# A change to a kernel

A Trainium2 kernel in Tile. Each change is traced through the code before it is run; then its result is given, and at the end why.

## The inputs

From the reference program:

~~~python
D_MODEL = 2048
BATCH = 1
SEQ = 256
DEPTH = 1
SSM_WIDTH = D_MODEL // 2
SSM_GROUP = 16
SSM_GROUPS = SSM_WIDTH // SSM_GROUP
SSM_STATE = 64
DT_MIN = 0.001
DT_MAX = 0.1
ATTN_HEADS = 8
HEAD_DIM = 128
ATTN_WIDTH = ATTN_HEADS * HEAD_DIM
MOBA_BLOCK = 256
MOBA_TOPK = 3
Q_BLOCK = 128
REL_BUCKETS = 32
REL_MAX_DIST = 128
D_FF = 4 * D_MODEL
N_MOD = 6
EPS = 1e-6
NEG_INF = -1e30
IN_WIDTH = SSM_WIDTH + 3 * ATTN_WIDTH + 2 * D_MODEL
kernel_name = "hybrid_s5_moba_gated_block"
_drawn_inputs = setup_inputs
def setup_inputs(seed: int = 0) -> dict:
    key = jax.random.key(seed)
    ks = jax.random.split(key, 24)
    f32 = jnp.float32
    nrm = lambda k, shape, s: jax.random.normal(k, shape, f32) * s
    n_idx = jnp.arange(SSM_STATE, dtype=f32)
    a_re = -0.5 + nrm(ks[4], (DEPTH, SSM_GROUPS, SSM_STATE), 0.01)
    a_im = math.pi * n_idx + nrm(ks[5], (DEPTH, SSM_GROUPS, SSM_STATE), 0.01)
    log_dt = jax.random.uniform(ks[6], (DEPTH, SSM_GROUPS), f32,
                                math.log(DT_MIN), math.log(DT_MAX))
    return {
        "x": nrm(ks[0], (BATCH, SEQ, D_MODEL), 1.0),
        "c": nrm(ks[1], (BATCH, D_MODEL), 1.0),
        "rel_bias": nrm(ks[2], (REL_BUCKETS, ATTN_HEADS), 0.5),
        "w_ada": nrm(ks[3], (DEPTH, D_MODEL, N_MOD * D_MODEL), 0.5 * D_MODEL ** -0.5),
        "b_ada": nrm(ks[7], (DEPTH, N_MOD * D_MODEL), 0.02),
        "norm_mix_g": 1.0 + nrm(ks[8], (DEPTH, D_MODEL), 0.02),
        "w_in": nrm(ks[9], (DEPTH, D_MODEL, IN_WIDTH), D_MODEL ** -0.5),
        "ssm_a_re": a_re,
        "ssm_a_im": a_im,
        "ssm_log_dt": log_dt,
        "ssm_b_re": nrm(ks[10], (DEPTH, SSM_GROUPS, SSM_STATE, SSM_GROUP), (2 * SSM_GROUP) ** -0.5),
        "ssm_b_im": nrm(ks[11], (DEPTH, SSM_GROUPS, SSM_STATE, SSM_GROUP), (2 * SSM_GROUP) ** -0.5),
        "ssm_c_re": nrm(ks[12], (DEPTH, SSM_GROUPS, SSM_GROUP, SSM_STATE), (2 * SSM_STATE) ** -0.5),
        "ssm_c_im": nrm(ks[13], (DEPTH, SSM_GROUPS, SSM_GROUP, SSM_STATE), (2 * SSM_STATE) ** -0.5),
        "ssm_d": nrm(ks[14], (DEPTH, SSM_WIDTH), 1.0),
        "w_glu": nrm(ks[15], (DEPTH, SSM_WIDTH, SSM_WIDTH), SSM_WIDTH ** -0.5),
        "b_glu": nrm(ks[16], (DEPTH, SSM_WIDTH), 0.02),
        "w_proj_ssm": nrm(ks[17], (DEPTH, SSM_WIDTH, D_MODEL), SSM_WIDTH ** -0.5),
        "w_proj_attn": nrm(ks[18], (DEPTH, ATTN_WIDTH, D_MODEL), ATTN_WIDTH ** -0.5),
        "w_out": nrm(ks[19], (DEPTH, D_MODEL, D_MODEL), D_MODEL ** -0.5),
        "norm_mlp_g": 1.0 + nrm(ks[20], (DEPTH, D_MODEL), 0.02),
        "w_ff1": nrm(ks[21], (DEPTH, D_MODEL, D_FF), D_MODEL ** -0.5),
        "w_ff2": nrm(ks[22], (DEPTH, D_FF, D_MODEL), D_FF ** -0.5),
        "norm_final_g": 1.0 + nrm(ks[23], (D_MODEL,), 0.02),
    }
def setup_inputs(seed=0):
    import zlib
    import numpy as np
    out = dict(_drawn_inputs(seed))
    spreads = {}
    factors = {'rel_bias': 3.412,
     'norm_mix_g': 8.0,
     'ssm_a_re': 64.0,
     'ssm_a_im': 64.0,
     'ssm_log_dt': 64.0,
     'ssm_b_re': 64.0,
     'ssm_b_im': 64.0,
     'ssm_c_re': 64.0,
     'ssm_c_im': 64.0,
     'w_glu': 2.732,
     'b_glu': 64.0,
     'norm_mlp_g': 6.184,
     'norm_final_g': 8.323}
    for name, (base, spread) in spreads.items():
        noise = np.random.default_rng([zlib.crc32(name.encode()), seed]).standard_normal(out[name].shape)
        drawn = base * np.exp(spread * noise) if base else spread * noise
        out[name] = __import__('jax').numpy.asarray(drawn.astype(out[name].dtype))
    for name, factor in factors.items():
        out[name] = (out[name] * factor).astype(out[name].dtype)
    return out
~~~

## The kernel

This version passes the check below. Parts that the changes do not touch are left out, as marked.

~~~python
import math
from contextlib import ExitStack, nullcontext
import numpy as np
import concourse.bacc as bacc
import concourse.bass as bass
import concourse.tile as tile
from concourse import mybir
from concourse.bass_utils import run_bass_kernel_spmd as _run
from concourse.masks import make_identity
F32 = mybir.dt.float32
F32R = mybir.dt.float32r
I32 = mybir.dt.int32
# ... lines 13 to 15 left out
P = 128
S = 256
D = 2048
KT = D // P
# ... lines 20 to 29 left out
PI2 = float(np.float32(np.round((2 * math.pi - PI1) * 2.0 ** 20) / 2.0 ** 20))
PI3 = 2 * math.pi - PI1 - PI2
SIN2PI = 2.0 * math.pi * (1.0 - 2.0 ** -21)
GELU_A = math.sqrt(0.044715)
GELU_B = math.sqrt(2.0 / math.pi)
VL = 383
# ... lines 36 to 49 stand in the diff
RS2 = .8
SEGS = ((2, 0, 2), (3, 0, 4), (4, 0, 4), (0, 2, 6), (1, 2, 6), (2, 2, 8), (3, 4, 8), (4, 4, 10), (0, 6, 10),
        (1, 6, 12), (2, 8, 12), (3, 8, 14), (4, 10, 16), (3, 14, 16), (0, 10, 16), (1, 12, 16), (2, 12, 16))
XP = ((0, 4), (4, 8), (8, 12), (12, 14), (14, 16))
RAT = 1.5
RSS = .43
# ... lines 56 to 59 left out
NB = 10
# ... lines 61 to 69 left out
class Kern:
    def __init__(self, ctx, tc, a, out):
        self.tc, self.nc, self.a, self.out = tc, tc.nc, a, out
        e = ctx.enter_context
        self.cp = e(tc.tile_pool(name="cp", bufs=1))
        self.big = e(tc.tile_pool(name="big", bufs=1))
        self.wp = e(tc.tile_pool(name="wp", bufs=3))
        self.ps = e(tc.tile_pool(name="ps", bufs=1, space=bass.MemoryType.PSUM))
        self.dr = e(tc.tile_pool(name="dr", bufs=1, space=bass.MemoryType.DRAM))
        self.lanes = {}
        self.early = True
        self.sown = self.seed = None
        self.pool8 = None
        self.last = self.gate = self.hgate = self.agate = None
        self.gates = []
        self.done = []
    def hot(self):
        return self.tc.high_priority(offset=HOT)
    def bank(self, name):
        return self.ps.tile([P, 512], F32, name=name, tag="mm", bufs=5)
    def four(self, name):
        if self.pool8 is None:
            return [self.bank(f"{name}{b}") for b in range(4)]
        self.pool8 = not self.pool8
        n = 1 if self.pool8 else 4
        return [(self.bank if b >= 4 - n else self.aux)(f"{name}{b}") for b in range(4)]
    def aux(self, name):
        return self.ps.tile([P, 512], F32, name=name, tag="ax", bufs=3)
    def tmp(self, name):
        return self.bank(name) if self.early else self.aux(name)
    def slot(self, tag, shape, dt=F32, name=None):
        return self.big.tile(shape, dt, name=name or tag, tag=tag, bufs=1)
    def a2(self, name):
        self.ahl = self.slot("AHL", [P, KT, 2, S], F32R, name=name)
        self.ah, self.al = self.ahl[:, :, 0, :], self.ahl[:, :, 1, :]
    def after(self, ins=None):
        return self.tc.issue_after(ins.ins) if ins else nullcontext()
    def pin(self, ins):
        return self.tc.keep_in_program_order(ins)
    def lane(self, name, jobs, rate, credit=0.0):
        self.lanes[name] = [list(jobs), rate, credit]
    def step(self):
        for ln in self.lanes.values():
            ln[2] = min(ln[2] + ln[1], 3.0)
            while ln[0] and ln[2] >= 1.0:
                ln[2] -= 1.0
                ln[0].pop(0)()
    def flush(self, *names):
        for n in names or list(self.lanes):
            while self.lanes[n][0]:
                self.lanes[n][0].pop(0)()
    def load(self, src, kt, c0):
        w = self.wp.tile([P, 1024], F32, name="wraw", tag="wraw", bufs=7)
        with self.after(self.last if self.early else None):
            self.last = self.nc.sync.dma_start(w, src[kt * P:(kt + 1) * P, c0:c0 + 1024])
        return w
    def split(self, hi, lo, src):
        with self.after(self.hgate):
            h = self.nc.scalar.copy(hi, src)
        with self.after(self.gate):
            s = self.nc.vector.tensor_sub(lo, src, hi.bitcast(F32))
# ... lines 131 to 137 stand in the diff
                if homes and n in homes:
                    hi, lo = homes[n]()
                else:
                    hi = self.wp.tile([P, 1024], F32R, name="whi", tag="whi", bufs=4)
                    lo = self.wp.tile([P, 1024], F32R, name="wlo", tag="wlo", bufs=4)
                self.gate, self.hgate = self.gates.pop(0) if self.gates else (None, None)
                self.split(hi, lo, w)
                self.gate = self.hgate = None
            yield kt, hi, lo
            self.step()
    def seeded(self, name, seeds):
        if self.sown:
            banks, self.sown = self.sown, None
            return banks
        banks = self.four(name)
        for bank, (old, view) in zip(banks, seeds or ()):
            with self.hot():
                self.seed = self.nc.scalar.copy(view(bank), old)
        return banks
    def tile_t(self, banks, hi, lo, xh, xl, first, last, turn=None, blks=range(8)):
        nc = self.nc
        for blk in blks:
            o = banks[blk // 2][:, (blk % 2) * S:(blk % 2 + 1) * S]
            c = slice(blk * P, (blk + 1) * P)
            with self.after(turn):
                nc.tensor.matmul(o, hi[:, c], xh, start=first and blk % 2 == 0, stop=False, skip_group_check=True)
            nc.tensor.matmul(o, hi[:, c], xl, start=False, stop=False, skip_group_check=True)
            self.mm = nc.tensor.matmul(o, lo[:, c], xh, start=False, stop=last, skip_group_check=True)
    def gemm_t(self, src, kts, c0, xh, xl, koff=0, mid=None, seeds=None, pre=None):
        banks = self.seeded("pt", seeds)
        n = len(kts)
        for i, (kt, hi, lo) in enumerate(self.stream(src, kts, c0)):
            turn = pre(kt) if pre else None
            if mid and i == n // 2:
                mid()
            self.tile_t(banks, hi, lo, xh[:, kt - koff, :], xl[:, kt - koff, :], not seeds and i == 0, i == n - 1, turn)
        return banks
    def gemm_2(self, src, kts, c0s, xh, xl, pre):
        banks = [[self.bank(f"pt{b}") for b in range(4)], [self.aux(f"pu{b}") for b in range(3)]]
        for i, (kt, hi, lo) in enumerate(self.stream(src, kts, c0s)):
            x, y, last = xh[:, kt, :], xl[:, kt, :], i >= 2 * len(kts) - 2
            self.tile_t(banks[i % 2], hi, lo, x, y, i < 2, last, blks=range(6 if i == 1 else 8))
            if i == 0:
                mm = self.mm
            if i == 1:
                pre((mm, self.mm))
                banks[1].append(self.bank("pu3"))
                self.tile_t(banks[1], hi, lo, x, y, True, last, blks=range(6, 8), turn=self.mm)
        return banks
    def stream2(self, src, kts, c0):
        for k0 in kts[::2]:
            with self.tc.high_priority(offset=OFF):
                w = self.wp.tile([P, 1024], F32, name="wraw", tag="wraw", bufs=7)
                self.last = self.nc.sync.dma_start(
                    w.rearrange("p (k n) -> p k n", k=2),
                    src[k0 * P:(k0 + 2) * P, c0:c0 + 512].rearrange("(k p) n -> p k n", p=P))
                hi = self.wp.tile([P, 1024], F32R, name="whi", tag="whi", bufs=4)
                lo = self.wp.tile([P, 1024], F32R, name="wlo", tag="wlo", bufs=4)
                self.gate, self.hgate = self.gates.pop(0) if self.gates else (None, None)
                self.split(hi, lo, w)
                self.gate = self.hgate = None
            yield k0, hi, lo
            self.step()
    def gemm_w(self, src, kts, c0, x2):
        nc = self.nc
        banks = self.four("pw")
        n = len(kts) // 2
        for i, (k0, hi, lo) in enumerate(self.stream2(src, kts, c0)):
            for b in range(4):
                c = [slice(k * 512 + b * P, k * 512 + (b + 1) * P) for k in range(2)]
                for k in range(2):
                    nc.tensor.matmul(banks[b], hi[:, c[k]], x2[:, k0 + k].rearrange("p h s -> p (h s)"),
                                     start=i + k == 0, stop=False, skip_group_check=True)
                for k in range(2):
                    self.mm = nc.tensor.matmul(banks[b][:, 0:S], lo[:, c[k]], x2[:, k0 + k, 0, :], start=False,
                                               stop=i == n - 1 and k == 1, skip_group_check=True)
        return banks
    def homes(self, at, tags):
# ... lines 216 to 226 left out
    def gemm_h(self, src, kts, c0, xh, xl, homes, tail, side=3, turns=((), ())):
        nc = self.nc
        banks = [self.bank(f"pn{b}") for b in range(4)]
        n = len(kts)
        def dot(t, s, i, kt, hi, lo):
            at = [z for j, z in turns[t] if i >= j][-1:]
            o, tk, c = banks[t * 2 + s], slice(t * P, (t + 1) * P), slice(s * 512, (s + 1) * 512)
            with self.after(self.turned[at[0]] if at else last):
                nc.tensor.matmul(o, xh[:, kt, tk], hi[:, c], start=i == 0, stop=False)
            nc.tensor.matmul(o, xl[:, kt, tk], hi[:, c], start=False, stop=False)
            self.mm = nc.tensor.matmul(o, xh[:, kt, tk], lo[:, c], start=False, stop=i == n - 1)
        held, last = [], None
        for i, unit in enumerate(self.stream(src, kts, c0, homes)):
            if i == n - tail - 2:
                self.lanes["ada"][1] = 0.0
            for t in range(2):
                if t and i >= n - tail:
                    held.append((i,) + unit)
                    continue
# ... lines 246 to 256 left out
    def gemm_e(self, src, kts, c0, xh, xl, homes, koff):
        nc = self.nc
        n = len(kts)
        def dot(o, t, c, i, kt, hi, lo, last=None):
            tk, kx = slice(t * P, (t + 1) * P), kt - koff
            with self.after(last):
                nc.tensor.matmul(o, xh[:, kx, tk], hi[:, c], start=i == 0, stop=False)
            nc.tensor.matmul(o, xl[:, kx, tk], hi[:, c], start=False, stop=False)
            self.mm = nc.tensor.matmul(o, xh[:, kx, tk], lo[:, c], start=False, stop=i == n - 1)
        first = [(self.bank("pe0"), slice(0, 512)), (self.aux("pe1"), slice(512, 1024))]
        held = []
        for i, unit in enumerate(self.stream(src, kts, c0, homes)):
            held.append((i,) + unit)
            for o, c in first:
                dot(o, 0, c, *held[-1])
        last = self.mm
        yield first
        then = []
        for name, c in (("pe2", slice(0, 512)), ("pe3", slice(512, 768)), ("pe4", slice(768, 1024))):
            o = (self.aux(name) if name == "pe3" else self.bank(name))[:, 0:c.stop - c.start]
            for u in held:
                dot(o, 1, c, *u, last=last)
            then.append((o, c))
        yield then
    def gemm_n(self, src, kts, c0, xh, xl, koff=0, tail=1, seeds=None, pre=None):
        nc = self.nc
        banks = self.seeded("pn", seeds)
        n = len(kts)
        held, prev = [], None
        for i, unit in enumerate(self.stream(src, kts, c0)):
            u = (i,) + unit
            held.append(u)
            turn = pre(unit[0]) if pre else None
            for t in range(2):
                if t and n - tail <= i < n - 1:
                    continue
                tk = slice(t * P, (t + 1) * P)
                for s in range(2):
                    o = banks[t * 2 + s]
                    c = slice(s * 512, (s + 1) * 512)
                    for q, kt, hi, lo in held if t else [u]:
                        kx = kt - koff
                        with self.after(prev if tail > 1 and i == n - 1 and t + s else turn):
                            nc.tensor.matmul(o, xh[:, kx, tk], hi[:, c], start=q == 0 and not seeds, stop=False,
                                             skip_group_check=bool(seeds))
                            nc.tensor.matmul(o, xl[:, kx, tk], hi[:, c], start=False, stop=False,
                                             skip_group_check=bool(seeds))
                            self.mm = last = nc.tensor.matmul(o, xh[:, kx, tk], lo[:, c], start=False, stop=q == n - 1,
# ... lines 305 to 309 left out
    def wide(self, *tags):
        out = []
        for tag in tags:
            n = {"VT": 4, "QT": 4}.get(tag, 2)
            t = self.slot(tag, [P, n, 1024], name="w" + tag)
            out += [t[:, i] for i in range(n)]
        return out
# ... lines 317 to 323 stand in the diff
                with self.after(self.last):
                    self.last = nc.sync.dma_start(w, self.a["wa0"][kt, j, i])
                ws.append(w.rearrange("p (k n) -> p k n", k=8))
        for j in (1, 0):
            p = bank[:, P * j:P * (j + 1)]
            with self.after(turns[1 - j]):
# ... lines 330 to 336 left out
            with self.after(self.root):
                self.scopy = nc.scalar.copy(acc, p)
            pc = bank[:, 256 + j:257 + j]
            self.adac = nc.tensor.matmul(pc, acc, self.ones[:, 0:1], start=True, stop=True, skip_group_check=True)
            with self.after(behind):
                dones[j](pc)
    def ada_two(self, dones):
        nc = self.nc
        st = {}
        own = self.wide("VT", "QT")
        def load(j, i):
            w = st[j, i] = own.pop(0)
            with self.after(self.last):
                self.last = nc.sync.dma_start(w, self.a["wa1"][j, i])
        def total(j, i):
            w = st.pop((j, i)).rearrange("p (k n) -> p k n", k=4)
            if i == 0 and j == 1:
                st["p"] = self.bank("adap")
            p = st["p"][:, 0:256]
            with self.after(self.mm):
# ... lines 357 to 360 left out
            if i == 3:
                acc = self.s4[:, 768 + 256 * j:1024 + 256 * j]
                with self.hot():
                    nc.scalar.copy(acc, p)
# ... lines 365 to 371 left out
    def ada_job(self, vec, k0, n, done):
        nc, v = self.nc, self.nc.vector
        pc = self.cp.tile([P, 2 * n], F32, name="pc", tag=f"pc{n}", bufs=3)
        st = {}
        def load(i):
            w = st[i] = self.wp.tile([P, 1024], F32, name="wraw", tag="wraw", bufs=7)
            r0 = vec * D + (k0 + i // 2) * P
            with self.after(self.last):
                ld = nc.sync.dma_start(w, self.a["wat"][r0:r0 + P, (i % 2) * 1024:(i % 2 + 1) * 1024])
            if self.early:
                self.last = ld
        def total(i):
            w = st.pop(i)
            with self.after(self.agate or (None if self.early else self.done[-1][0])):
                v.scalar_tensor_tensor(w, w, 1.0, self.cb[:, (i % 2) * 1024:(i % 2 + 1) * 1024], op0=OP.mult,
                                       op1=OP.mult, accum_out=pc[:, i:i + 1])
            if i == 2 * n - 1:
                s = self.cp.tile([P, n], F32, name="pcs", tag=f"pcs{n}", bufs=2)
                v.tensor_add(s, pc[:, 0::2], pc[:, 1::2])
                done(s)
# ... lines 392 to 399 left out
    def cb_part(self, i, gate=None):
        p = self.aux("adab")
        for k in range(4):
            self.nc.tensor.transpose(p[:, k * P:(k + 1) * P], self.rc[:, 4 * i + k:4 * i + k + 1].to_broadcast([P, P]),
                                     self.ident)
        with self.after(gate):
            self.nc.scalar.copy(self.cb[:, 512 * i:512 * i + 512], p)
    def ada_bcast(self, cols, dst, gate=None):
        p = self.aux("adab")
        for i in range(4):
            with self.after(gate):
                self.nc.tensor.transpose(p[:, i * P:(i + 1) * P], cols[:, i:i + 1].to_broadcast([P, P]), self.ident)
        self.nc.scalar.copy(dst, p)
    def col(self, name, n):
        return self.cp.tile([P, n], F32, name=name, tag=name)
    def consts(self):
# ... lines 416 to 427 left out
        self.id2 = self.col("id2", 64)
        v.tensor_add(self.id2, self.ident[:, 0:64], self.ident[:, 64:128])
# ... lines 430 to 432 left out
    def rows(self):
        nc, a = self.nc, self.a
        self.cols = self.col("cols", 136)
        nc.gpsimd.dma_start(self.cols, a["cols"])
        self.gmix = self.cols[:, 0:16]
        self.gmlp = self.cols[:, 16:32]
        self.bglu = self.cols[:, 32:40]
        self.bada = [self.cols[:, 40 + 16 * i:56 + 16 * i] for i in range(6)]
    def load_x(self):
        self.x = self.slot("X16", [P, 2, D], name="x")
        def piece(t, c):
            with self.after(None if self.early else self.last):
                self.nc.sync.dma_start(self.x[:, t, c], self.a["x"][0, t * P:(t + 1) * P, c])
        return [lambda t=t, c=c: piece(t, slice(c, c + 1024)) for c in (0, 1024) for t in range(2)]
    def rstd(self, ss, n, name, base=None):
# ... lines 448 to 451 left out
        nc.vector.tensor_scalar(v, ss, 1.0 / D, EPS if base is None else base, op0=OP.mult, op1=OP.add)
# ... lines 453 to 458 left out
    def rest(self, parts, name):
        b = self.col(name, 1)
        self.nc.vector.reduce_sum(b, parts, axis=AX.X)
        self.nc.vector.tensor_scalar(b, b, 1.0 / D, EPS, op0=OP.mult, op1=OP.add)
        return b
    def norm1(self):
        nc, v = self.nc, self.nc.vector
        x = self.x
        p = self.bank("ss")[:, 0:S]
        jk = self.slot("S1", [P, KT, S], name="junk")
        for i, (k0, k1) in enumerate(XP):
            sq = nc.scalar.activation(jk[:, k0:k1], x[:, k0:k1], AF.Square)
            m = (k1 - k0) // 2
            v.tensor_add(jk[:, k0:k0 + m], jk[:, k0:k0 + m], jk[:, k0 + m:k1])
            for k in range(k0, k0 + m):
                with self.after(self.bv if i == 3 else None):
                    nc.tensor.matmul(p, self.ones, jk[:, k], start=k == 0, stop=k1 == KT and k == k0 + m - 1)
# ... lines 476 to 481 left out
        nc.scalar.copy(sb, p)
        q = self.bank("sst")
# ... lines 484 to 486 left out
        q = self.bank("rb")
        for t in range(2):
            nc.tensor.transpose(q[:, t * P:(t + 1) * P], r[:, t:t + 1].to_broadcast([P, P]), self.ident)
# ... lines 490 to 492 left out
    def scale_x(self, kts):
        x = self.x[:, kts[0]:kts[-1] + 1, :]
        self.nc.vector.tensor_mul(x, x, self.R[:, None, :].to_broadcast([P, len(kts), S]))
    def make_h0(self, kt, A, B):
        nc, v = self.nc, self.nc.vector
        h = self.big.tile([P, 2, S], F32, name="htmp", tag="htmp", bufs=1)
        a, b, x = A[:, kt:kt + 1], B[:, kt:kt + 1], self.x[:, kt, :]
        hh = nc.scalar.activation(self.ah[:, kt, :], x, AF.Identity, scale=a, bias=b)
        v.tensor_scalar(h[:, 0], x, a, b, op0=OP.mult, op1=OP.add)
        self.h0 = (v.tensor_sub(self.al[:, kt, :], h[:, 0], self.ah[:, kt, :].bitcast(F32)), hh)
        self.done.append(self.h0)
    def make_h1(self, kts, A, B):
        nc, v = self.nc, self.nc.vector
        for ks in self.pairs(kts):
            o = slice(ks[0], ks[-1] + 1)
            h = self.big.tile([P, 2, S], F32, name="htmp", tag="htmp", bufs=1)
            with self.after(self.done[-1][0]):
                self.scale_x(ks)
            for k, kt in enumerate(ks):
                nc.scalar.activation(h[:, k, :], self.x[:, kt, :], AF.Identity, scale=A[:, kt:kt + 1],
                                     bias=B[:, kt:kt + 1])
            self.split(self.ah[:, o, :], self.al[:, o, :], h)
    def bias_prep(self):
# ... lines 516 to 521 left out
        nc.gpsimd.tensor_copy(rw.rearrange("b (r h) -> b r h", h=H), rb[:, None, :].to_broadcast([32, P // H, H]))
        p = self.bank("bv")
# ... lines 524 to 528 left out
    def bias_load(self):
        self.tz = self.slot("S5", [P, H, S], name="tz")
        s = self.scr
        for g in range(8):
            src = bass.AP(tensor=s.tensor, offset=s.offset + 127 - 16 * g, ap=[[H * VL - 1, 16], [VL, H], [1, S]])
            self.nc.gpsimd.dma_start(self.tz[16 * g:16 * g + 16], src)
# ... lines 535 to 561 left out
        are, aim, ldt = par[:, 0:32], par[:, 32:64], par[:, 64:96]
# ... lines 563 to 587 left out
    def ssm_sines(self):
# ... lines 589 to 592 left out
        with self.after(self.done[-1][1]):
# ... lines 594 to 602 left out
        pre = tmp(7)
        v.tensor_add(pre, tmp(4), sh)
# ... lines 605 to 612 left out
    def ssm_ratio(self):
# ... lines 614 to 616 left out
        are, aim = par[:, 0:32], par[:, 32:64]
        pre, pim, t, den = tmp(7), self.Aim[:, 0], tmp(9), tmp(8)
# ... lines 619 to 623 left out
        v.tensor_mul(fr, pre, are)
# ... lines 625 to 628 left out
        v.tensor_mul(t, pre, aim)
        v.tensor_sub(fi, fi, t)
        v.tensor_mul(fi, fi, den)
        self.fr, self.fi = fr, fi
    def ssm_load(self):
        self.spar = self.s4[:, 0:96]
        self.nc.gpsimd.dma_start(self.spar, self.a["spar"][:, 0:96])
        self.d2 = self.col("d2", 32)
# ... lines 637 to 643 stand in the diff
            self.nc.sync.dma_start(self.ct, self.a["ct"])
    def ssm_cc(self):
        self.cc = self.slot("QT", [P, 2, 32, 4, 16], name="cc")
        for i in range(2):
            self.nc.scalar.activation(self.cc[:, i, :, 0, :], self.ct[:, i], AF.Copy, scale=1.0 - 2.0 * i)
    def cmul(self, orr, oi, ar, ai, xr, xi, neg=False):
        v = self.nc.vector
        n = int(np.prod(xr.shape[2:]))
        sh = list(xr.shape)
        t1, t2 = [self.tt[:, i, 0:32 * n] for i in range(2)]
        if len(sh) == 3:
            t1, t2 = [z.rearrange("p (j q) -> p j q", q=16) for z in (t1, t2)]
            bc = lambda s: s[:, :, None].to_broadcast(sh)
        else:
            t1, t2 = [z.rearrange("p (j k q) -> p j k q", k=sh[2], q=16) for z in (t1, t2)]
            bc = lambda s: s[:, :, None, None].to_broadcast(sh)
# ... lines 660 to 663 left out
    def parts(self, build, part):
        ops = []
        def job(i):
            if i == 0:
                ops.extend(build(part))
            with self.after(self.done[-1][0]):
                for op in ops[2 * i:2 * i + 2]:
                    op()
        return [lambda i=i: job(i) for i in range(3)]
    def ssm_build1(self, part):
# ... lines 674 to 686 left out
    def ssm_build2(self, i, b):
        nc = self.nc
        self.VT = self.bp.rearrange("p i j s c -> p i j (s c)")
        p = self.aux("trv")
        for k in range(8):
            for h in range(2):
                q = slice(64 * h, 64 * h + 64)
                nc.tensor.matmul(p[q, k * 64:(k + 1) * 64], self.VT[q, i, 8 * b + k, :], self.ident[q, q],
                                 start=True, stop=True)
        nc.scalar.copy(self.VT[:, i, 8 * b:8 * b + 8, :], p.rearrange("q (k n) -> q k n", n=64))
    def ssm_build3(self, part):
        c = self.cc
        A1, A2 = [(self.Are[:, k], self.Aim[:, k]) for k in range(2)]
        if part == 0:
            return self.cmul(c[:, 0, :, 1], c[:, 1, :, 1], *A1, c[:, 0, :, 0], c[:, 1, :, 0], neg=True)
        else:
# ... lines 703 to 712 stand in the diff
                nc.scalar.copy(nr[:, i], self.cmp[:, 2 + i, 8 * b:8 * b + 8, None, :].to_broadcast([P, 8, 4, 16]))
        def block(b):
            nr = self.tt[:, b % 2].rearrange("p (i j s c) -> p i j s c", i=2, s=4, c=16)
            js = slice(8 * b, 8 * b + 8)
            p = self.aux("rk")
            for k in range(8):
                for i in range(2):
                    for h in range(2):
                        q = slice(64 * h, 64 * h + 64)
                        nc.tensor.matmul(p[q, k * 64:(k + 1) * 64], nr[q, i, k].rearrange("p s c -> p (s c)"),
                                         self.cc[q, i, 8 * b + k].rearrange("p s c -> p (s c)"),
                                         start=i == 0, stop=i == 1)
            pv = p.rearrange("q (k n) -> q k n", n=64)
# ... lines 726 to 744 stand in the diff
        for ks in self.pairs(kts):
            p = self.tmp("trh")
            for k, kt in enumerate(ks):
                for t in range(2):
                    self.nc.tensor.transpose(p[:, k * S + t * P:k * S + (t + 1) * P],
                                             x[:, t, kt * P:(kt + 1) * P], self.ident)
            yield p
    def put_h(self, x, kts):
        self.xr = self.slot("RT", [P, 8, S], name="xr")
        for ks, p in zip(self.pairs(kts), self.make_h_t(x, kts)):
            self.nc.scalar.copy(self.xr[:, ks[0] - kts[0]:ks[-1] + 1 - kts[0], :], p.rearrange("p (k s) -> p k s", s=S))
    def make_h(self, kts, A, B):
        nc = self.nc
        for ks in self.pairs(kts):
            h = self.big.tile([P, 2, S], F32, name="htmp", tag="htmp", bufs=1)
            for k, kt in enumerate(ks):
                nc.scalar.activation(h[:, k, :], self.xr[:, kt - kts[0], :], AF.Identity,
                                     scale=A[:, kt:kt + 1], bias=B[:, kt:kt + 1])
            o = slice(ks[0], ks[-1] + 1)
            self.split(self.ah[:, o, :], self.al[:, o, :], h)
    def attn1(self, h):
# ... lines 766 to 772 left out
        st = self.cp.tile([P, 6], F32, name="ast", tag="ast", bufs=2)
        for i, c, z in ((0, slice(0, 128), self.tz[:, h, 128:256]), (1, slice(128, 384), self.tz[:, h, :])):
            v.tensor_tensor_reduce(s[:, c], p[:, c], z, -scale, 3e38, OP.add, OP.min, accum_out=st[:, i:i + 1])
        for i, c in enumerate((slice(0, 128), slice(128, 384))):
# ... lines 777 to 781 left out
    def attn2(self, h):
# ... lines 783 to 787 left out
        nc.scalar.copy(pT, p2[:, 0:384])
    def attn3(self, h):
# ... lines 790 to 796 left out
        nc.scalar.copy(self.yatt[:, h, :], p3[:, 0:S])
    def attn_jobs(self):
# ... lines 799 to 804 left out
        for h in range(H):
            jobs.append(job((self.attn2, h)))
            jobs.append(job((self.attn3, h), (self.attn1, h + 2)) if h + 2 < H else job((self.attn3, h)))
        return jobs
    def hop(self, out, q):
        for j4 in range(4):
            for s in range(4):
                for h in range(2):
                    u = self.U2[64 * h + 16 * s:64 * h + 16 * s + 16, j4, :]
                    y = (self.yT if out else self.uT)[32 * j4 + 16 * h:32 * j4 + 16 * h + 16, s]
# ... lines 815 to 819 left out
    def hop_out(self):
        self.yT = self.slot("S3", [P, 4, 8, 64], name="yT")
        self.hop(True, self.nc.gpsimd)
    def ssm_start(self):
        self.rw = self.slot("SV", [P, 4, 512], name="rw")
        self.sri = self.slot("S5", [P, 2, 2, 512], name="sri")
        self.nc.vector.memset(self.sri.rearrange("p e i (j c) -> p (e i j) c", c=64)[:, :, 0:1], 0.0)
        self.nc.vector.memset(self.rw[:, 3].rearrange("p (k c) -> p k c", c=64)[:, :, 0:1], 0.0)
    def ssm_table(self, b):
        nc, v = self.nc, self.nc.vector
        if b == 0:
            self.tbl = self.slot("S3", [P, 2, 2, 512], name="tbl")
        cs, sn = self.tbl[:, b % 2, 0], self.tbl[:, b % 2, 1]
        v.tensor_mul(sn.rearrange("p (k c) -> p k c", c=64), self.cvec[:, None, :].to_broadcast([P, 8, 64]),
                     self.g[:, b::4, None].to_broadcast([P, 8, 64]))
# ... lines 835 to 857 left out
    def ssm_in(self, b):
# ... lines 859 to 868 left out
        nc.scalar.copy(dk.rearrange("p (k c) -> p k c", c=64)[:, :, 1:64],
                       self.mag4[:, b::4, None].to_broadcast([P, 8, 63]))
# ... lines 871 to 876 left out
    def ssm_scan(self, b):
# ... lines 878 to 884 left out
        lo = lambda z: f(z)[:, :, 0:63]
        hi = lambda z: f(z)[:, :, 1:64]
        v.tensor_mul(hi(sr), lo(wr), lo(cs))
        v.tensor_mul(lo(t1), lo(wi), lo(sn))
        v.tensor_sub(hi(sr), hi(sr), lo(t1))
        v.tensor_mul(hi(si), lo(wr), lo(sn))
        v.tensor_mul(lo(t1), lo(wi), lo(cs))
        v.tensor_add(hi(si), hi(si), lo(t1))
    def ssm_ys(self, b):
        nc = self.nc
        p = self.aux("ys")
        for k in range(8):
            c = slice(k * 64, (k + 1) * 64)
            j = 4 * k + b
            for i in range(3):
                for h in range(2):
# ... lines 901 to 904 left out
                    else:
                        nc.tensor.matmul(p[q, c], self.RT[q, j, :], self.U2[q, b, c], start=False, stop=True)
        nc.scalar.copy(self.U2[:, b, :], p)
    def ssm_gelu(self):
        nc, v = self.nc, self.nc.vector
        for h in range(4):
            y = self.U2[:, h, :]
            t = self.big.tile([P, 512], F32, name="gt", tag="htmp", bufs=1)
            with self.after(self.done[-1][1]):
# ... lines 914 to 918 left out
    def body(self):
        nc, a, v = self.nc, self.a, self.nc.vector
        with self.hot():
# ... lines 922 to 930 left out
            x = self.x = self.slot("X16", [P, KT, S], name="xt")
            for k0, k1 in XP:
                nc.sync.dma_start(x[:, k0:k1, :], a["xt"][:, k0:k1, :])
            self.ident = self.col("ident", P)
            make_identity(nc, self.ident)
            self.cz = self.tz0[:, 1536:2048].rearrange("p (k m) -> p k m", k=KT)
# ... lines 937 to 942 left out
        A1, B1 = self.col("A1", KT), self.col("B1", KT)
        A2, B2 = self.col("A2", KT), self.col("B2", KT)
# ... lines 945 to 959 left out
        win = a["w_in"][0]
        with self.tc.high_priority(offset=OF1):
# ... lines 962 to 965 left out
            self.a2("ah")
            one0 = lambda kt: {1: fin_scale(1, A1, lambda: self.gmix, kt, 1), 0: fin_shift(0, B1, kt, 1)}
            self.ada_one(0, self.aux("adap"), one0(0), (self.sst, self.sst), self.x0)
            self.make_h0(0, A1, B1)
            with self.after(self.h0[0]):
                v.tensor_copy(self.R, self.rb[:, 0:S])
        self.gates = [(self.h0[0], self.scopy), (self.h0[0], self.h0[1])]
        def one(turns):
# ... lines 974 to 979 stand in the diff
        two, two_load, two_total = self.ada_two((fin_scale(1, A1, lambda: self.gmix, 2, 2), fin_shift(0, B1, 2, 2)))
# ... lines 981 to 1002 stand in the diff
            if part and "p" not in gpart:
                gpart["p"] = self.slot("S4", [P, 8, S], name="gp")
            if not part:
                self.ga = self.slot("X16", [P, KT, S], name="ga")
            t = gpart["p"] if part else self.ga
            return [(t[:, 2 * b:2 * b + 2, :], pair) for b in range(4)]
        gpart = {}
# ... lines 1010 to 1016 stand in the diff
            v.tensor_add(s, acc, self.bada[vec][:, 4 * ch:4 * ch + 4])
            return s
        def fin_g1(ch):
            def f(acc):
                g1t[ch] = gcol(2, ch, acc)
            return f
        def g1_row(ch):
            while ch not in g1t:
                self.lanes["ada"][0].pop(0)()
# ... lines 1026 to 1028 left out
        late = self.ahead(mod2(0) + mod2(1) + sum([self.ada_job(2, 4 * ch, 4, fin_g1(ch)) for ch in range(4)], [])
                          + mod2(2) + mod2(3))
        ready = {0, 1}
        def need(kt):
            while kt not in ready:
                self.lanes["ada"][0].pop(0)()
        cols = (1024, 2048, 3072, 0, 4096)
        begun = set()
        homes = (lambda: qk_home(0), lambda: qk_home(1), v_home, u_home, lambda: g_home(True))
        def qkvu(which, k0, k1, pre=None, after=None):
            old = homes[which]() if which in begun else None
            gemm = self.gemm_n if which == 2 else self.gemm_t
            pre = pre or need
            def hook(kt):
                turn = pre(kt)
                if kt == k0 + 1 and after in begun and self.pool8 is not None:
                    self.sown = self.seeded("pn" if after == 2 else "pt", homes[after]())
# ... lines 1046 to 1055 stand in the diff
                fin(acc)
                self.make_h1(range(k0, k0 + 2), A1, B1)
                ready.update((k0, k0 + 1))
                if k0 == 4:
                    self.lanes["ada"][1] = R1
                if k0 == KT - 2:
                    self.lanes["ada"][1] = R3
                    self.lanes["ssm"][1] = SR2
            return f
        chain = sum([self.ada_job(1, k0, 2, fin_scale(1, A1, lambda: self.gmix, k0, 2))
# ... lines 1066 to 1095 stand in the diff
                                                       lambda: self.ssm_trigs((0, 1))], 0.7)
            if n == NB:
                self.pool8 = None
        self.flush("ssm", "tab")
        ga = self.ga
        self.asc = ga[:, 8:14, :].rearrange("p k s -> p (k s)").rearrange("p (i n) -> p i n", i=2)
        self.yatt = self.slot("T", [P, 8, S], name="yatt")
        gb = self.slot("S1", [P, KT, S], name="gb")
# ... lines 1104 to 1109 left out
        for b in range(4):
            bgl += [lambda b=b: self.ssm_in(b), lambda b=b: scan(b)]
            if b:
                bgl.append(lambda b=b: self.ssm_ys(b - 1))
            if b < 2:
                bgl.append(lambda b=b: table(b + 2))
        bgl.append(lambda: self.ssm_ys(3))
        bgl.append(self.ssm_gelu)
        bgl.append(self.hop_out)
        self.lane("m", self.attn_jobs() + [self.ssm_start], RAT, -2.0)
        self.lanes["ada"][1] = RS0
        def to_ssm():
            self.flush("m")
            self.lane("m", bgl, RSS)
            self.lanes["ada"][1] = RS1
        for i in range(1, 4):
            if i == 3:
                self.lanes["ada"][1] = RS2
            dst, c0 = ((ga, 4096), (ga, 5120), (gb, 6144), (gb, 7168))[i]
            banks = self.gemm_t(win, range(KT), c0, self.ah, self.al, mid=to_ssm if i == 1 else None)
            for b in range(4):
                nc.scalar.copy(dst[:, (i % 2) * 8 + 2 * b:(i % 2) * 8 + 2 * b + 2, :],
                               banks[b].rearrange("p (k s) -> p k s", s=S))
        self.flush("m")
        self.lanes["ada"][1] = RPA
        def sig(t, q):
            d = t[:, 4 * q:4 * q + 4, :].rearrange("p k s -> p (k s)")
            with self.after(self.done[-1][1]):
                nc.scalar.activation(d, d, AF.Sigmoid)
        self.lane("sig", [lambda t=t, q=q: sig(t, q) for t in (gb, ga) for q in range(4)], 1.0)
        yh = self.slot("SV", [P, 8, S], F32R, name="yh")
        yl = self.slot("S5", [P, 8, S], F32R, name="yl")
# ... lines 1142 to 1152 left out
        self.gate, self.hgate = self.done[-4]
# ... lines 1154 to 1156 left out
        banks = self.gemm_t(a["w_glu"][0], range(8), 0, yy[:, 0], yy[:, 1])
# ... lines 1158 to 1169 left out
        mh, ml = self.ah, self.al
# ... lines 1171 to 1179 left out
        self.lane("x", self.load_x(), .25, -.5)
        self.lane("g1", [lambda ch=ch: g1_row(ch) for ch in range(4)], .25)
        self.lanes["ada"][1] = RWO
# ... lines 1183 to 1185 left out
        for cg in range(2):
            if cg:
                self.pin(nc.scalar.activation(self.col("dum1", 1), self.eps, AF.Sqrt))
            if cg:
                parts = self.gemm_h(a["w_out"][0], range(KT), cg * 1024, mh, ml, self.homes(
                    KT - TW, ("VT", "QT", "T", "SV", "S3", "RT", "S5")), TW,
                                    turns=((), ((KT - 3, 1),)))
                banks = next(parts)
            else:
                banks = self.gemm_n(a["w_out"][0], range(KT), cg * 1024, mh, ml)
# ... lines 1196 to 1213 left out
        def norm2(t, turn):
            add1(t)
            turn()
            with self.hot():
# ... lines 1218 to 1223 left out
                for c in range(2):
                    trh.append(self.tmp("trh"))
# ... lines 1226 to 1229 left out
            def piece(c):
                tk = slice(t * P, (t + 1) * P)
                with self.hot():
                    h = self.big.tile([P, 4, P], F32, name="htmp", tag="htmp", bufs=1)
# ... lines 1234 to 1238 left out
                return self.done[-1]
# ... lines 1240 to 1242 left out
        next(parts)
        h01 = []
        piece1 = norm2(1, lambda: h01.append(piece0(1)))
# ... lines 1246 to 1248 left out
        self.gates = [(None, None)] + [(scaled[0], None)] * 2 + [(scaled[0], roots[0])] * 2 + [(h01[0], h00[1])]
        self.gates += [(scaled[1], self.square), (scaled[1], roots[1])]
        g2b = self.slot("S3", [P, D], name="g2b")
# ... lines 1252 to 1337 left out
        parts = []
# ... lines 1339 to 1394 left out
def _layouts(i):
    f = lambda n: np.asarray(i[n])[0]
    cols = [f("norm_mix_g").reshape(16, P), f("norm_mlp_g").reshape(16, P), f("b_glu").reshape(8, P),
# ... lines 1398 to 1427 left out
~~~

## The check

Each version is built for the chip and then run in the instruction-level simulator with its race detector on. The run must end, and the outputs must be finite and agree with the reference within bounds. A version can fail by a data race, a semaphore race, a deadlock, NaN or inf, wrong values, a read of memory that it has not written, or a refusal by the build. The simulator fills memory that was never written with NaN and refuses most reads of bytes that still belong to an earlier tile. Tile gives a tile its slot at its first write; tiles of one tag take their slots in the order in which the code first writes them, while other ready work may be reordered; a deadlock over slots is found when the kernel is built. The race detector takes semaphore waits and drains, with what follows from them, as order. Queue order serves between TensorE's matmuls and transposes, except in the row-tile case below; on another engine it does not order a compute instruction's write after an earlier compute instruction's read, whatever the distance. It also counts as data races, when nothing orders them, two engines on one PSUM bank and 32-partition quadrant, reads included; two matmuls from different row tiles of one tiling mode into one bank and quadrant; and two Pool instructions in which different Q7 cores both read or both write the same 16 partitions, the cores being counted from each operand's start partition. A wait on an engine's compute instruction covers its earlier compute instructions. Most reads of SBUF or PSUM bytes last written under another tensor's name are refused, padding included.

## Change 1, to the kernel above

~~~diff
--- before.py
+++ after.py
@@ -36,14 +36,14 @@
 OFF = 300
 HOT = 4000
 OF1 = 3000
-SR1 = .36
+SR1 = .22
 SR2 = 1.4
 SC = 0.0
 NS = 2
 SL = 3
 R0 = 1.25
 R1 = .92
-R3 = .1
+R3 = .05
 R4 = .9
 RS0 = 1.0
 RS1 = .25
@@ -131,7 +131,10 @@
         self.done.append((s, h))
         return s
     def stream(self, src, kts, c0, homes=None):
-        tiles = [(kt, c0) for kt in kts] if isinstance(c0, int) else [(kt, c) for kt in kts for c in c0]
+        if kts is None:
+            tiles = c0
+        else:
+            tiles = [(kt, c0) for kt in kts] if isinstance(c0, int) else [(kt, c) for kt in kts for c in c0]
         for n, (kt, c) in enumerate(tiles):
             with self.tc.high_priority(offset=OFF):
                 w = self.load(src, kt, c)
@@ -317,7 +320,7 @@
     def ada_one(self, kt, bank, dones, turns, behind=None):
         nc = self.nc
         ws = []
-        own = self.wide("S5", "RT") if kt else None
+        own = self.wide("S5", "S3") if kt else None
         for j in (1, 0):
             for i in range(2):
                 w = own.pop(0) if own else self.wp.tile([P, 1024], F32, name="wraw", tag="wraw", bufs=7)
@@ -637,7 +640,8 @@
         self.nc.gpsimd.dma_start(self.d2, self.a["spar"][:, 96:128])
     def ssm_load_bc(self):
         self.cmp = self.slot("S5", [P, 4, 32, 16], name="cmp")
-        self.ct = self.slot("RT", [P, 2, 32, 16], name="ct")
+        self.ct = self.wp.tile([P, 1024], F32, name="wraw", tag="wraw", bufs=7).rearrange(
+            "p (i j c) -> p i j c", i=2, c=16)
         with self.after(self.last):
             self.nc.sync.dma_start(self.cmp[:, 0:2], self.a["bt"])
         with self.after(self.last):
@@ -703,10 +707,6 @@
             return self.cmul(c[:, 0, :, 2:4], c[:, 1, :, 2:4], *A2, c[:, 0, :, 0:2], c[:, 1, :, 0:2], neg=True)
     def ssm_build4(self):
         nc, v = self.nc, self.nc.vector
-        def diag():
-            self.RT = self.slot("RT", [P, 32, 64], name="rt")
-            v.tensor_mul(self.RT, self.id2[:, None, :].to_broadcast([P, 32, 64]),
-                         self.d2[:, :, None].to_broadcast([P, 32, 64]))
         def spread(b):
             nr = self.tt[:, b % 2].rearrange("p (i j s c) -> p i j s c", i=2, s=4, c=16)
             for i in range(2):
@@ -726,19 +726,21 @@
             for s in range(4):
                 o = self.RT[:, js, 16 * s:64]
                 v.scalar_tensor_tensor(o, pv[:, :, 0:64 - 16 * s], self.rmask[:, s:s + 1], o, op0=OP.mult, op1=OP.add)
-        def first():
-            diag()
-            spread(0)
         def rest(b):
             if b < 3:
                 spread(b + 1)
             block(b)
-        return [first] + [lambda b=b: rest(b) for b in range(4)]
+        return [lambda: spread(0)] + [lambda b=b: rest(b) for b in range(4)]
+    def ssm_diag(self):
+        self.RT = self.slot("RT", [P, 32, 64], name="rt")
+        self.nc.vector.tensor_mul(self.RT, self.id2[:, None, :].to_broadcast([P, 32, 64]),
+                                  self.d2[:, :, None].to_broadcast([P, 32, 64]))
     def ssm_builds(self):
         return ([self.ssm_load_bc] + [lambda: None] * 2 + [self.ssm_cc]
-                + sum([self.parts(self.ssm_build1, i) for i in range(4)], [])
-                + sum([self.parts(self.ssm_build3, i) for i in (0, 1)], [])
-                + [lambda i=i, b=b: self.ssm_build2(i, b) for i in range(2) for b in range(4)] + self.ssm_build4())
+                + sum([self.parts(self.ssm_build1, i) for i in (0, 1)], [])
+                + sum([self.parts(self.ssm_build3, i) for i in (0, 1)], []) + self.ssm_build4() + [self.bias_load]
+                + sum([self.parts(self.ssm_build1, i) for i in (2, 3)], [])
+                + [lambda i=i, b=b: self.ssm_build2(i, b) for i in range(2) for b in range(4)])
     def pairs(self, kts):
         return [kts[i:i + 2] for i in range(0, len(kts), 2)]
     def make_h_t(self, x, kts):
@@ -974,6 +976,8 @@
             with self.tc.high_priority(offset=OF1):
                 with self.after(self.h0[0]):
                     self.scale_x(range(1, 2))
+                with self.after(self.done[-1][0]):
+                    self.ssm_diag()
                 self.ada_one(1, self.bank("adap"), one0(1), turns)
                 self.make_h0(1, A1, B1)
             self.gates = [(self.h0[0], self.scopy), (self.h0[0], self.h0[1])]
@@ -981,22 +985,24 @@
         def second(i):
             with self.tc.high_priority(offset=OF1):
                 turn = None
-                for z in two[4 * i:4 * i + 4]:
+                for z in two[4 * i - 8:4 * i - 4] if i < 4 else ():
                     two_load(*z)
-                for z in two[4 * i - 4:4 * i] if i else ():
+                for z in two[4 * i - 16:4 * i - 12] if i > 3 else ():
                     turn = two_total(*z)
-                if i == 2:
+                if i == 5:
                     self.make_h1(range(2, 4), A1, B1)
             return turn
         self.qk = self.slot("S1", [P, 2, 8, S], name="qk")
         self.v = self.slot("SV", [P, 2, 1024], name="v")
-        self.uT = self.slot("S3", [P, 4, 8, 64], name="uT")
+        self.uT = None
         pair = lambda p: p.rearrange("p (k s) -> p k s", s=S)
         def qk_home(i):
             return [(self.qk[:, i, 2 * b:2 * b + 2, :], pair) for b in range(4)]
         def v_home():
             return [(self.v[:, b // 2, (b % 2) * 512:(b % 2 + 1) * 512], lambda p: p) for b in range(4)]
         def u_home():
+            if self.uT is None:
+                self.uT = self.slot("S3", [P, 4, 8, 64], name="uT")
             return [(self.uT[:, :, 2 * b:2 * b + 2, :], lambda p: p.rearrange("p (k c s) -> p s k c", k=2, s=4))
                     for b in range(4)]
         def g_home(part):
@@ -1010,7 +1016,8 @@
         def evac(homes, banks):
             for (d, view), bank in zip(homes, banks):
                 with self.hot():
-                    nc.scalar.copy(d, view(bank))
+                    c = nc.scalar.copy(d, view(bank))
+            return c
         g1t = {}
         def gcol(vec, ch, acc):
             s = self.cp.tile([P, 4], F32, name="gc", tag=f"gc{ch}", bufs=1)
@@ -1046,10 +1053,25 @@
                     self.gates = [(None, None), (None, self.seed)]
                 return turn
             banks = gemm(win, range(k0, k1), cols[which], self.ah, self.al, seeds=old, pre=hook)
-            self.gates = []
             with self.after(self.seed if self.sown else None):
-                evac(g_home(False) if which == 4 and k1 == KT else homes[which](), banks)
+                c = evac(g_home(False) if which == 4 and k1 == KT else homes[which](), banks)
             begun.add(which)
+            return c
+        def units_ug(pre):
+            order = [(3, 0), (3, 1), (4, 0), (4, 1), (3, 2), (3, 3), (4, 2), (4, 3)]
+            banks = {}
+            for i, (kt, hi, lo) in enumerate(self.stream(win, None, [(kt, cols[w]) for w, kt in order])):
+                w = order[i][0]
+                turn = pre(kt)
+                if w not in banks:
+                    banks[w] = self.four("pt")
+                self.tile_t(banks[w], hi, lo, self.ah[:, kt, :], self.al[:, kt, :], kt == 0, kt == 3, turn)
+                if i == 5:
+                    evac(u_home(), banks[3])
+                    self.sown = self.seeded("pt", homes[0]())
+                    self.gates = [(None, None)] * 2 + [(None, self.seed)]
+            evac(g_home(True), banks[4])
+            begun.update((3, 4))
         def fin_h(k0):
             fin = fin_shift(0, B1, k0, 2)
             def f(acc):
@@ -1066,30 +1088,37 @@
                      + self.ada_job(0, k0, 2, fin_h(k0)) for k0 in range(4, KT, 2)], [])
         self.lane("ada", [], 0.0)
         pairs = self.gemm_2(win, range(2), cols[0:2], self.ah, self.al, one)
+        self.gates = [(None, None)] * 2
         for w in range(2):
-            evac(qk_home(w), pairs[w])
+            self.gates.append((None, evac(qk_home(w), pairs[w])))
             begun.add(w)
         turn = {}
         def early(kt):
             i = turn["n"] = turn.get("n", -1) + 1
-            if i in (0, 1, 2):
+            if i in (2, 3, 4):
                 return second(i)
-            if i == 3:
+            if i == 5:
+                turn["t"] = second(i)
                 self.early = False
                 ready.update((2, 3))
                 self.lane("ada", self.ahead(chain) + late, R0, 1.0)
+                return turn["t"]
         def par(f):
             with self.after(self.done[-1][0]):
                 f()
         self.lane("par", [lambda: par(self.ssm_angles), lambda: par(self.ssm_exps)] + [lambda: None] * 4
                   + [lambda: par(self.ssm_sines), lambda: par(self.ssm_ratio)], 1.0)
-        def ready_bias():
-            self.bias_load()
+        def built():
             self.lanes["ada"][1] = R4
-        self.lane("ssm", [lambda: None] * SL + self.ssm_builds() + [ready_bias], SR1, SC)
+        self.lane("ssm", [lambda: None] * SL + self.ssm_builds() + [built], SR1, SC)
         self.pool8 = True
         for n, u in enumerate(SEGS):
-            qkvu(*u, pre=early if n < 2 else None, after=SEGS[n + 1][0] if n < NB else None)
+            if n == 0:
+                self.gates += [(None, None), (None, qkvu(*u, pre=early))]
+                units_ug(early)
+            if n < 3:
+                continue
+            qkvu(*u, after=SEGS[n + 1][0] if n < NB else None)
             if n == 13:
                 self.hop_in()
                 self.lane("tab", [lambda: None] * 4 + [lambda: self.ssm_table(0), lambda: self.ssm_table(1),
~~~

### Trace

1. The hunks, in order.
 - Constants: `SR1` .36→.22 and `R3` .1→.05, both lane rates.
 - `stream`: with `kts is None`, `c0` is itself a list of (kt, column) pairs.
 - `ada_one`: the kt=1 weights move from slots S5+RT to S5+S3.
 - `ssm_load_bc`: `ct` moves from slot RT to a `wraw` tile.
 - `diag` leaves `ssm_build4` and becomes `ssm_diag`, run inside `one`, so RT is written early.
 - `ssm_builds`: build3, build4 and `bias_load` (tile `tz`, slot S5) now precede build1 parts 2 and 3 and build2.
 - `second`: loads at i=2,3, totals at i=4,5, `make_h1` at i=5.
 - `uT`: its S3 slot is created lazily in `u_home`.
 - `evac` and `qkvu` return the last copy, and `self.gates = []` is removed.
 - `units_ug` interleaves groups 3 (u) and 4 (g) over kt 0 to 3. It holds both sets of PSUM banks at once (tags mm, 5 slots, and ax, 3 slots).
 - The `SEGS` loop runs n=0, then `units_ug`, and skips n=1 and n=2.

2. `stream` indices. `order` gives the pairs (0,0), (1,0), (0,4096), (1,4096), (2,0), (3,0), (2,4096), (3,4096), since `cols[3]` is 0 and `cols[4]` is 4096. `tile_t` gets `first` at kt 0 and `last` at kt 3 for each group. This is consistent with the loop's `w = order[i][0]`.

3. Do the gates run out or go stale? After `gemm_2` the list is two empty pairs plus two with qk copies. `self.gates += [...]` fetches the list object before the right side runs. The v segment's two units pop two entries from that same object, then two are appended. No hook reassigns it, because `after` is None for that call, and None is not in `begun`. Later hooks set two entries at kt = k0+1, and the next two streamed units use them. Every gate names an already emitted copy. Nothing is lost here.

4. S3. `ada_one` writes its two weight halves there in `one`; `uT` takes S3 at its first write, `evac(u_home(), ...)` at i == 5. The older tile's readers were all emitted in `one`. This closes.

5. RT. `ssm_diag` reads `id2` and `d2`. `id2` is built in `consts`, and `d2` is loaded in `ssm_load` under that name; the call sites stand in omitted lines. `block(b)` reads and rewrites `self.RT` later, and `ct` no longer wants RT. No conflict shows.

6. S5. Once `bias_load` writes `tz`, `cmp` is gone. `spread` reads `self.cmp[:, 2 + i]` before that in the new order. Do build1 parts 2 and 3 read `cmp`? The body of `ssm_build1` is left out, so this stays open and carries no weight.

7. `early` by hand. `turn["n"]` starts at -1. The v segment `(2, 0, 2)` has two units, giving i=0 and 1, neither in (2, 3, 4). `units_ug` then gives:
 - index 0 (u, kt 0): i=2, loads `two[0:4]`.
 - index 1 (u, kt 1): i=3, loads `two[4:8]`.
 - index 2 (g, kt 0): i=4, totals `two[0:4]`.
 - index 3 (g, kt 1): i=5, totals `two[4:8]`, then `make_h1(range(2, 4))`.
 - index 4 (u, kt 2): the first to need `ah[:, 2]`, which i=5 has emitted.
 The eight loads match the eight views from `wide("VT", "QT")`, 4+4, so this data order works.

8. PSUM banks. `pool8` starts True. For v, `four` flips it to False: n=4, four mm banks, evacuated when `qkvu` ends. For u it flips to True: n=1, so b=0..2 are `aux` and b=3 is one mm bank; this fills ax. For g it flips to False: four mm banks. u and g together make 5 mm and 3 ax, exactly both tags. Does anything else hold an mm bank meanwhile?

9. Yes. `total` does `if i == 0 and j == 1: st["p"] = self.bank("adap")`, and every total uses `p = st["p"][:, 0:256]`. There is no second allocation for j=0. So `adap` is first written in `second(4)` and used through `second(5)`. At index 2, `turn = pre(kt)` runs before `banks[w] = self.four("pt")`, so the first writes of tag mm go: u's b3 (index 0), `adap` (index 2's totals), then g's b0, b1, b2, b3. That is six live tiles on `bufs=5`. v's and qk's banks are already counted as released.

10. Can g's b3 get a slot? Its first write is blk 6 of index 2. One of the five earlier tiles must be released:
 - g's b0..b2 are read only by `evac(g_home(True), banks[4])` at the very end.
 - u's b3 is read by the evacuation at i == 5, after u's kt 2 and 3 matmuls. Those need `ah[:, 2:4]` from `make_h1`, emitted in `second(5)` after its totals. `make_h1` uses `A1`, `B1` columns 2 and 3, which the `ada_two` dones are given to finish.
 - `adap` is released only after the totals of `second(5)`.

11. Could the totals of `second(5)` run before blk 6 of index 2, being under `high_priority(offset=OF1)`? They stand under `with self.after(self.mm)`, and `after` is `issue_after`, an ordering edge to each instruction of the block on that instruction's engine. At index 3, `self.mm` is what `tile_t` left at index 2: blk 7's last matmul, into g's b3. The `step()` between runs only `par` jobs, since `ada` is empty and `ssm` starts with credit 0.0 and placeholders; nothing printed there resets `self.mm`. The matmul body of `total` (lines 357 to 360) is left out, but it writes PSUM under an edge on `self.mm`, so TensorE is the natural reading.

12. The cycle: g b3's first write waits for a slot; the nearest slot is `adap`'s; its release waits for the `second(5)` totals; those are ordered behind blk 7 of index 2, which uses g b3. u's bank leads back to the same totals. In the earlier version the last totals came at the first unit of the u segment, with v's four banks, `adap` and u's one bank, and v's evacuation freed slots without the totals. That release is what the interleaving removes.

13. Remaining places. The wraw-based `ct` has 1024 columns, equal to 2·32·16, and is read once in `ssm_cc`; it occupies one of 7 wraw slots for a few jobs. `self.sown = self.seeded("pt", homes[0]())` at i == 5 flips to the 3-ax set after u's evacuation and adds one mm bank, which u's b3 would free. Nothing new there.

14. Ranking. The slot cycle is found while the kernel is built and holds on any schedule, as it rests on bank counts and explicit edges. The open `cmp` question of step 6 would come second. The forecast is a deadlock over the mm slots; the remaining doubt lies in the unseen lines of `total`.

Verdict before the run: it deadlocks (chance of passing: 14 in 100).

### Result

The version deadlocked.

~~~text
DeadlockException: Deadlock detected!
Tile rw_3952 (needed by I-3955, InstMemset from kernel.py::829) is waiting for a slot of tag 'SV' of pool 'big' (bufs=1); all of that tag's slots are held by v_245.
Tile pt0_833 (needed by I-837, InstTensorCopy from kernel.py::158) is waiting for a slot of tag 'ax' of pool 'ps' (bufs=3); all of that tag's slots are held by pt0_571, pt1_572, pt2_573.
Tile pt3_664 (needed by I-683, InstMatmult from kernel.py::166) is waiting for a slot of tag 'mm' of pool 'ps' (bufs=5); all of that tag's slots are held by adap_639, pt0_661, pt1_662, pt2_663, pt3_574.
Tile whi_860 (needed by I-862, InstTensorCopy from kernel.py::128) is waiting for a slot of tag 'whi' (without tag= or offset=, a tile's tag is its name) of pool 'wp' (bufs=4); all of that tag's slots are held by whi_635, whi_691, whi_752, whi_800.
Tile wraw_936 (needed by I-937, InstDMACopy from kernel.py::124) is waiting for a slot of tag 'wraw' (without tag= or offset=, a tile's tag is its name) of pool 'wp' (bufs=7); all of that tag's slots are held by wraw_745, wraw_841, wraw_858, wraw_888, wraw_895, wraw_898, wraw_928.
If the tiles on a line above must be live at the same time, raise bufs= for their tag or give some of them another tag.
  line 1453, in kernel: with tile.TileContext(nc, schedule_with_timeline_sim=True) as tc, ExitStack() as ctx:
~~~

## Trying a fix

Step 12 found this: in the mm line, pt3_664 is g's b3, adap_639 the accumulator, pt0_661 to pt2_663 g's others, pt3_574 u's b3. All eight totals must precede g's first matmul; `second(4)` is the last hook before it.

~~~diff
--- before.py
+++ after.py
@@ -988,5 +988,5 @@
                 for z in two[4 * i - 8:4 * i - 4] if i < 4 else ():
                     two_load(*z)
-                for z in two[4 * i - 16:4 * i - 12] if i > 3 else ():
+                for z in two if i == 4 else ():
                     turn = two_total(*z)
                 if i == 5:
~~~

The totals now follow u's kt 1 matmuls only, so `adap` can be released without any g matmul, and g's b3 takes its slot. Both groups of four loads are already emitted, and `make_h1` stays at i=5. At most five mm tiles are then needed together. The remaining risk is a second fault behind the deadlock, above all whether build1 parts 2 and 3 still need `cmp` after `tz` takes S5. Chance of passing: 69 in 100.

The patched version passed the check.

The run confirms that no slot cycle is left and that the build order with `tz` before build1 parts 2 and 3 passes; it was not run on a chip. The patch cures the fault. It gives up spreading the totals over two units: all eight now stand before g's kt 0 matmuls in the code. How a total writes `adap` stands in left-out lines, so the account of its release rests on the printed edge, the message's holders and the pass. "must precede g's first matmul" is too strong: `adap` has to be free before blk 6. Shifting `second` and `early` one unit earlier is another place, untested.

## Why change 1 failed

The rule comes from the message: a tile waits until its tag has a free slot, so at least one holder must be releasable without anything that has to follow the waiting write. In the original kernel the last totals came at u's first unit, with no g banks open, and v's evacuation freed slots without them. The message's other lines likely follow from this one.

On a chip. The build stops while the instructions are being ordered, so no program exists and nothing reaches a chip.

The trace in hindsight. The trace's forecast was right, and steps 9 to 12 decided it. Step 13, "is read once in `ssm_cc`": the loop `for i in range(2)` makes two activations, one per half of `ct`. Step 11, "runs only `par` jobs": five steps at .22 bring `ssm` to 1.10, so it pops a placeholder, and the fifth `par` entry is empty too; `self.mm` is untouched. Step 11 rested on the unseen matmul of `total`; the holders support it. Step 9 assumed the unseen order of `two`; the message's numbering of the tiles agrees. The `cmp` doubt of step 6 is not settled by the deadlock, but the patched version keeps that order of builds and passed, so the order is not a fault for the check.

To carry over. When two accumulation groups are interleaved over a shared slot tag, count, at each first write, every tile of that tag that is still held, including helper banks; where all slots are held, check that at least one holder can be released without anything that has to follow that write.
